# A change to a kernel

A Trainium2 kernel in Tile. Each change is traced through the code before it is run; then its result is given, and at the end why.

## The inputs

From the reference program:

~~~python
D_MODEL = 2048
BATCH = 1
SEQ = 512
DEPTH = 1
ATTN_WIDTH = D_MODEL // 2
HEAD_DIM_ATTN = 128
N_HEADS_ATTN = ATTN_WIDTH // HEAD_DIM_ATTN
DILATION_PATTERNS = ((128, 1), (512, 4), (2048, 16))
RET_WIDTH = D_MODEL // 2
N_HEADS_RET = 4
RET_V_DIM = RET_WIDTH // N_HEADS_RET
RET_QK_DIM = RET_V_DIM // 2
RET_CHUNK = 128
MIX_WIDTH = ATTN_WIDTH + RET_WIDTH
IN_SPLIT_SIZES = (ATTN_WIDTH, ATTN_WIDTH, ATTN_WIDTH, ATTN_WIDTH,
                  N_HEADS_RET * RET_QK_DIM, N_HEADS_RET * RET_QK_DIM, RET_WIDTH, RET_WIDTH)
IN_PROJ_WIDTH = sum(IN_SPLIT_SIZES)
IN_SPLIT_IDX = tuple(int(i) for i in np.cumsum(IN_SPLIT_SIZES)[:-1])
NORM_EPS = 1e-6
MASK_VALUE = -1e30
kernel_name = "hybrid_dilated_attn_retention_encoder"
_drawn_inputs = setup_inputs
def setup_inputs(seed: int = 0) -> dict:
    key = jax.random.key(seed)
    ks = jax.random.split(key, 10)
    f32 = jnp.float32
    x = jax.random.normal(ks[0], (BATCH, SEQ, D_MODEL), f32)
    c = jax.random.normal(ks[1], (BATCH, D_MODEL), f32)
    norm_gain = 1.0 + 0.02 * jax.random.normal(ks[2], (DEPTH, D_MODEL), f32)
    w_ada = 0.5 * D_MODEL ** -0.5 * jax.random.normal(ks[3], (DEPTH, D_MODEL, 3 * D_MODEL), f32)
    b_ada = 0.02 * jax.random.normal(ks[4], (DEPTH, 3 * D_MODEL), f32)
    w_in = D_MODEL ** -0.5 * jax.random.normal(ks[5], (DEPTH, D_MODEL, IN_PROJ_WIDTH), f32)
    w_out = MIX_WIDTH ** -0.5 * jax.random.normal(ks[6], (DEPTH, MIX_WIDTH, D_MODEL), f32)
    gamma = 1.0 - jnp.exp2(-5.0 - jnp.arange(N_HEADS_RET, dtype=f32))
    base_logit = jnp.log(gamma) - jnp.log1p(-gamma)
    ret_decay_logit_f = base_logit[None] + 0.1 * jax.random.normal(ks[7], (DEPTH, N_HEADS_RET), f32)
    ret_decay_logit_b = base_logit[None] + 0.1 * jax.random.normal(ks[8], (DEPTH, N_HEADS_RET), f32)
    final_gain = 1.0 + 0.02 * jax.random.normal(ks[9], (D_MODEL,), f32)
    return {"x": x, "c": c, "norm_gain": norm_gain, "w_ada": w_ada, "b_ada": b_ada,
            "w_in": w_in, "w_out": w_out, "ret_decay_logit_f": ret_decay_logit_f,
            "ret_decay_logit_b": ret_decay_logit_b, "final_gain": final_gain}
def setup_inputs(seed=0):
    import zlib
    import numpy as np
    out = dict(_drawn_inputs(seed))
    spreads = {}
    factors = {'norm_gain': 8.0, 'b_ada': 3.662, 'final_gain': 2.789}
    for name, (base, spread) in spreads.items():
        noise = np.random.default_rng([zlib.crc32(name.encode()), seed]).standard_normal(out[name].shape)
        drawn = base * np.exp(spread * noise) if base else spread * noise
        out[name] = __import__('jax').numpy.asarray(drawn.astype(out[name].dtype))
    for name, factor in factors.items():
        out[name] = (out[name] * factor).astype(out[name].dtype)
    return out
~~~

## The kernel

This version passes the check below.

~~~python
import math
from contextlib import ExitStack
import concourse.bass as bass
import concourse.tile as tile
from concourse import mybir
from concourse.masks import make_identity
from concourse._compat import with_exitstack
F32 = mybir.dt.float32
F32R = mybir.dt.float32r
I32 = mybir.dt.int32
AF = mybir.ActivationFunctionType
ALU = mybir.AluOpType
AX = mybir.AxisListType
PSUM = bass.MemoryType.PSUM
P = 128
D = 2048
S = 512
NT = S // P
NK = D // P
HD = 128
N_HEADS_A = 8
N_HEADS_R = 4
RET_V = 256
EPS = 1e-6
SLOPES = [2.0 ** (-8.0 * (h + 1.0) / N_HEADS_A) for h in range(N_HEADS_A)]
SCALE = HD ** -0.5
MASK = -1e30
TW = 2 * S - P
OFF = S - P
OFF_QA, OFF_KA, OFF_VA, OFF_ZA = 0, 1024, 2048, 3072
OFF_QR, OFF_KR, OFF_VR, OFF_ZR = 4096, 4608, 5120, 6144
UC = 256
CHUNKS = [1, 2, 2, 3, 4, 4]
N_PERSIST = 2
RAW, WB, LOOK, EB, YB = 3, 3, 2, 1, 20
@with_exitstack
def trunk_kernel(ctx, tc, x, c, norm_gain, w_ada, b_ada, w_in, w_out, dec_f, dec_b, final_gain, out):
    nc = tc.nc
    x2, o2 = x[0], out[0]
    wi, wo, wa = w_in[0], w_out[0], w_ada[0]
    const = ctx.enter_context(tc.tile_pool(name="const", bufs=1))
    wp = ctx.enter_context(tc.tile_pool(name="wp", bufs=2))
    psP = ctx.enter_context(tc.tile_pool(name="psP", bufs=4, space=PSUM))
    ps_scope = ExitStack()
    psA = ps_scope.enter_context(tc.tile_pool(name="psA", bufs=3, space=PSUM))
    psM = ps_scope.enter_context(tc.tile_pool(name="psM", bufs=1, space=PSUM))
    small = ctx.enter_context(tc.tile_pool(name="small", bufs=8))
    def bank(pool, nm):
        return pool.tile([P, 512], F32, tag="b", name=nm)
    def f32(ap):
        return ap.bitcast(F32)
    def raw_tile():
        return wp.tile([P, 1024], F32, tag="raw", name="raw", bufs=RAW)
    def rsqrt_mean(dst, ss, inv_n, n):
        ms = small.tile([P, 4], F32, tag="ms", name="ms")
        nc.vector.tensor_scalar(ms[:, :n], ss, inv_n, EPS, op0=ALU.mult, op1=ALU.add)
        nc.gpsimd.tensor_tensor(dst, ms[:, :n], mhalf[:, :n], op=ALU.pow)
    def mm3(o, lh, ll, rh, rl, start, stop):
        nc.tensor.matmul(o, lh, rh, start=start, stop=False, skip_group_check=True)
        nc.tensor.matmul(o, lh, rl, start=False, stop=False, skip_group_check=True)
        nc.tensor.matmul(o, ll, rh, start=False, stop=stop, skip_group_check=True)
    c_row = const.tile([NK, P], F32, name="c_row")
    nc.sync.dma_start(c_row, c.rearrange("b (k p) -> (b k) p", p=P))
    hp_scope = ExitStack()
    hp = hp_scope.enter_context(tc.tile_pool(name="hp", bufs=1, side="right"))
    hh = [hp.tile([P, S], F32R, name=f"hh{k}") for k in range(NK)]
    hl = [hp.tile([P, S], F32R, name=f"hl{k}") for k in range(NK)]
    xn_scope = ExitStack()
    xp = xn_scope.enter_context(tc.tile_pool(name="xp", bufs=1, side="right"))
    aap = xn_scope.enter_context(tc.tile_pool(name="aap", bufs=2, side="right"))
    ident = const.tile([P, P], F32, name="ident")
    make_identity(nc, ident)
    ones = const.tile([P, P], F32, name="ones")
    nc.gpsimd.memset(ones, 1.0)
    mhalf = const.tile([P, 4], F32, name="mhalf")
    nc.gpsimd.memset(mhalf, -0.5)
    mln2 = const.tile([P, 1], F32, name="mln2")
    nc.gpsimd.memset(mln2, -math.log(2.0))
    ps0 = bank(psM, "ps0")
    nc.tensor.transpose(ps0[:, 0:NK], c_row, ident[0:NK, 0:NK])
    ct = const.tile([P, NK], F32, name="ct")
    ce = const.tile([P, NK], F32, name="ce")
    nc.scalar.activation(ce, ps0[:, 0:NK], AF.Exp, scale=-1.0)
    nc.vector.tensor_scalar_add(ce, ce, 1.0)
    nc.vector.reciprocal(ce, ce)
    nc.vector.tensor_tensor(ct, ps0[:, 0:NK], ce, op=ALU.mult)
    av = const.tile([P, NK], F32, name="av")
    sv = const.tile([P, NK], F32, name="sv")
    md = const.tile([P, 2 * NK], F32, name="md")
    def ada_pieces(k0, nk):
        n = nk * P
        acc = aap.tile([P, 2, 4 * P], F32, tag="aacc", name="aacc")
        npc = max(1, 1024 // (2 * n))
        def piece(kr, npc):
            raw = aap.tile([P, 1024], F32, tag="araw", name="araw", bufs=4)
            rv = raw[:, : npc * 2 * n].rearrange("p (a b f) -> p a b f", a=npc, b=2)
            src = wa[kr * P : (kr + npc) * P, 0 : 2 * D].rearrange(
                "(a p) (b f) -> p a b f", p=P, b=2
            )[:, :, :, k0 * P : k0 * P + n]
            if npc == 1:
                nc.sync.dma_start(rv[:, 0], src[:, 0])
            else:
                for b in range(2):
                    nc.sync.dma_start(rv[:, :, b], src[:, :, b])
            for a in range(npc):
                if kr + a == 0:
                    nc.vector.tensor_scalar_mul(acc[:, :, :n], rv[:, a], ct[:, 0:1])
                else:
                    nc.vector.scalar_tensor_tensor(
                        acc[:, :, :n], rv[:, a], ct[:, kr + a : kr + a + 1], acc[:, :, :n],
                        op0=ALU.mult, op1=ALU.add,
                    )
        def sums():
            ks = slice(k0, k0 + nk)
            for b in range(2):
                ps = bank(psM, "psm")
                for j in range(nk):
                    nc.tensor.transpose(ps[:, j * P : (j + 1) * P], acc[:, b, j * P : (j + 1) * P], ident)
                for j in range(nk):
                    junk = aap.tile([P, P], F32, tag="junk", name="junk")
                    col = b * NK + k0 + j
                    nc.scalar.activation(
                        junk, ps[:, j * P : (j + 1) * P], AF.Identity, accum_out=md[:, col : col + 1]
                    )
            nc.vector.tensor_tensor(sv[:, ks], md[:, ks], bg[:, ks], op=ALU.add)
            sl = slice(NK + k0, NK + k0 + nk)
            nc.vector.tensor_tensor(av[:, ks], md[:, sl], bg[:, sl], op=ALU.add)
            nc.vector.tensor_tensor(av[:, ks], av[:, ks], bg[:, 32 + k0 : 32 + k0 + nk], op=ALU.mult)
        def make_h(k):
            ps = bank(psM, "psx")
            for t in range(NT):
                nc.tensor.transpose(ps[:, t * P : (t + 1) * P], xn[t][:, k * P : (k + 1) * P], ident)
            tmp = aap.tile([P, S], F32, tag="ht", name="ht")
            for dst in (hh[k], tmp):
                nc.scalar.activation(
                    dst, ps, AF.Identity, scale=av[:, k : k + 1], bias=sv[:, k : k + 1]
                )
            nc.vector.tensor_tensor(hl[k], tmp, f32(hh[k]), op=ALU.subtract)
        return (
            [(lambda kr=kr: piece(kr, npc)) for kr in range(0, NK, npc)]
            + [sums]
            + [(lambda k=k: make_h(k)) for k in range(k0, k0 + nk)]
        )
    nxt = ada_pieces(0, CHUNKS[0])
    for f in nxt[: -1 - CHUNKS[0]]:
        f()
    bg_row = const.tile([48, P], F32, name="bg_row")
    nc.sync.dma_start(bg_row[0:32, :], b_ada[:, 0 : 2 * D].rearrange("b (k p) -> (b k) p", p=P))
    nc.sync.dma_start(bg_row[32:48, :], norm_gain.rearrange("b (k p) -> (b k) p", p=P))
    dec = const.tile([P, 8], F32, name="dec")
    nc.tensor.transpose(ps0[:, 64:112], bg_row, ident[0:48, 0:48])
    bg = const.tile([P, 48], F32, name="bg")
    nc.vector.tensor_copy(bg, ps0[:, 64:112])
    nc.vector.tensor_scalar_add(bg[:, 16:32], bg[:, 16:32], 1.0)
    ssx = const.tile([P, NT, 2], F32, name="ssx")
    rsx = const.tile([P, NT], F32, name="rsx")
    xn = []
    cuts = [(0, 1024, D)] * (NT - 1) + [(0, 1536, D)]
    for t in range(NT):
        xt = xp.tile([P, D], F32, name=f"xt{t}")
        for a, b in zip(cuts[t], cuts[t][1:]):
            nc.sync.dma_start(xt[:, a:b], x2[t * P : (t + 1) * P, a:b])
        xn.append(xt)
    for t in range(NT):
        for h, (a, b) in enumerate(zip(cuts[t], cuts[t][1:])):
            sq = aap.tile([P, 1536], F32, tag="sq", name="sq", bufs=1)
            nc.scalar.activation(sq[:, : b - a], xn[t][:, a:b], AF.Square, accum_out=ssx[:, t, h : h + 1])
        ms = small.tile([P, 2], F32, tag="ms2", name="ms2", bufs=2)
        nc.vector.tensor_scalar(ms[:, 0:1], ssx[:, t, 0:1], 1.0 / D, EPS, op0=ALU.mult, op1=ALU.add)
        nc.vector.scalar_tensor_tensor(
            ms[:, 1:2], ssx[:, t, 1:2], 1.0 / D, ms[:, 0:1], op0=ALU.mult, op1=ALU.add
        )
        nc.gpsimd.tensor_tensor(rsx[:, t : t + 1], ms[:, 1:2], mhalf[:, 0:1], op=ALU.pow)
        for a, b in ((0, 256), (256, 1024), (1024, D)) if t == NT - 1 else ((0, D),):
            nc.vector.tensor_scalar_mul(xn[t][:, a:b], xn[t][:, a:b], rsx[:, t : t + 1])
    for f in nxt[-1 - CHUNKS[0] :]:
        f()
    dec = const.tile([P, 8], F32, name="dec")
    nc.sync.dma_start(dec[:, 0:4], dec_f[0:1, :].to_broadcast([P, 4]))
    nc.sync.dma_start(dec[:, 4:8], dec_b[0:1, :].to_broadcast([P, 4]))
    dlt = const.tile([P, TW], F32, name="dlt")
    lcn = const.tile([P, TW], F32, name="lcn")
    lg = const.tile([P, 8], F32, name="lg")
    nlg = const.tile([P, 8], F32, name="nlg")
    def table_pieces(scratch):
        V = nc.vector
        t2 = scratch[:, 0:TW]
        tf = scratch[:, TW : 2 * TW]
        ti = tf.bitcast(I32)
        def p0():
            nc.gpsimd.iota(ti, pattern=[[1, TW]], base=-OFF, channel_multiplier=-1)
            V.tensor_copy(dlt, ti)
            nc.scalar.activation(lcn, dlt, AF.Abs)
        def p1():
            V.tensor_single_scalar(t2, lcn, 256.0, op=ALU.is_le)
            V.tensor_single_scalar(lcn, lcn, 64.0, op=ALU.is_le)
        def p2():
            V.tensor_single_scalar(ti, ti, 15, op=ALU.bitwise_and)
            V.scalar_tensor_tensor(lcn, ti, 0.0, lcn, op0=ALU.is_equal, op1=ALU.add)
        def p3():
            V.tensor_single_scalar(ti, ti, 3, op=ALU.bitwise_and)
            V.scalar_tensor_tensor(t2, ti, 0.0, t2, op0=ALU.is_equal, op1=ALU.mult)
        def p4():
            V.tensor_tensor(lcn, lcn, t2, op=ALU.add)
            V.tensor_scalar(t2, lcn, 2.0, math.log(2.0), op0=ALU.is_equal, op1=ALU.mult)
        def p5():
            V.tensor_scalar(tf, lcn, 3.0, math.log(3.0), op0=ALU.is_equal, op1=ALU.mult)
            V.tensor_tensor(t2, t2, tf, op=ALU.add)
        def p6():
            V.tensor_scalar(tf, lcn, 0.0, MASK, op0=ALU.is_equal, op1=ALU.mult)
            V.tensor_tensor(lcn, t2, tf, op=ALU.add)
        def p7():
            e8 = small.tile([P, 8], F32, tag="e8", name="e8", bufs=1)
            z8 = small.tile([P, 8], F32, tag="z8", name="z8", bufs=1)
            q8 = small.tile([P, 8], F32, tag="q8", name="q8", bufs=1)
            nc.scalar.activation(e8, dec, AF.Abs)
            nc.scalar.activation(e8, e8, AF.Exp, scale=-1.0)
            V.tensor_scalar_add(z8, e8, 2.0)
            V.reciprocal(z8, z8)
            V.tensor_tensor(z8, z8, e8, op=ALU.mult)
            V.tensor_tensor(q8, z8, z8, op=ALU.mult)
            V.memset(lg, 1.0 / 19.0)
            for n in range(17, 0, -2):
                V.tensor_tensor(lg, lg, q8, op=ALU.mult)
                V.tensor_scalar_add(lg, lg, 1.0 / n)
            V.tensor_tensor(lg, lg, z8, op=ALU.mult)
            V.tensor_single_scalar(e8, dec, 0.0, op=ALU.min)
            V.scalar_tensor_tensor(lg, lg, -2.0, e8, op0=ALU.mult, op1=ALU.add)
            V.tensor_scalar_mul(nlg, lg, -1.0)
        return [p0, p1, p2, p3, p4, p5, p6, p7]
    yp = ctx.enter_context(tc.tile_pool(name="yp", bufs=YB))
    ytiles = [None] * NK
    def y_new(k):
        ytiles[k] = yp.tile([P, S], F32, tag="y", name=f"y{k}")
        return ytiles[k]
    queue = []
    pending = []
    def conv(src, n):
        hi = wp.tile([P, 512], F32R, tag="whi", name="whi", bufs=WB)
        lo = wp.tile([P, 512], F32R, tag="wlo", name="wlo", bufs=WB)
        dh, dl = hi[:, :n], lo[:, :n]
        if len(src.shape) == 3:
            dh = dh.rearrange("p (k f) -> p k f", k=src.shape[1])
            dl = dl.rearrange("p (k f) -> p k f", k=src.shape[1])
        nc.scalar.copy(dh, src)
        nc.vector.tensor_tensor(dl, src, f32(dh), op=ALU.subtract)
        return hi, lo
    def shared_conv(c0s, k0, nk):
        m = len(c0s)
        lo_c = min(c0s)
        st = {}
        def cv(j):
            if "raw" not in st:
                raw = raw_tile()
                rv = raw[:, : nk * m * UC].rearrange("p (k f) -> p k f", k=nk)
                nc.sync.dma_start(
                    rv,
                    wi[k0 * P : (k0 + nk) * P, lo_c : lo_c + m * UC].rearrange("(k p) f -> p k f", p=P),
                )
                st["raw"] = rv
            off = (c0s[j] - lo_c) // UC
            if nk == 1:
                if off // 2 not in st:
                    a, b = off // 2 * 512, min(off // 2 * 512 + 512, m * UC)
                    st[off // 2] = conv(st["raw"][:, 0, a:b], b - a)
                w = st[off // 2]
                o = off % 2 * UC
                return w[0][:, o : o + UC], w[1][:, o : o + UC]
            return conv(st["raw"][:, :, off * UC : (off + 1) * UC], nk * UC)
        return [(lambda j=j: cv(j)) for j in range(m)]
    def run_queue():
        while queue:
            f = queue.pop(0)
            if f is None:
                return
            f()
    def feed(item):
        pending.append((item, item["conv"]()))
        if len(pending) > LOOK:
            flush_one()
    def flush_one():
        item, wt = pending.pop(0)
        item["mm"](wt)
        run_queue()
    def flush():
        while pending:
            flush_one()
    def unit_items(mode, c0, k0, nk, pss, start, stop, post, cvf=None):
        items = []
        hold = {}
        ks = list(range(k0, k0 + nk))
        for a in range(0, nk, 2):
            kk = ks[a : a + 2]
            def cv(a=a, kk=kk):
                if a % 4 == 0:
                    m = min(4, nk - a)
                    raw = raw_tile()
                    nc.sync.dma_start(
                        raw[:, : m * UC].rearrange("p (k f) -> p k f", k=m),
                        wi[(k0 + a) * P : (k0 + a + m) * P, c0 : c0 + UC].rearrange(
                            "(k p) f -> p k f", p=P
                        ),
                    )
                    hold["raw"] = raw
                return conv(hold["raw"][:, (a % 4) * UC : (a % 4 + len(kk)) * UC], len(kk) * UC)
            def mm(wt, kk=kk, last=(a + 2 >= nk)):
                if "ps" not in hold:
                    hold["ps"] = pss()
                ps = hold["ps"]
                wh = wt[0].rearrange("p (k f) -> p k f", f=UC)
                wl = wt[1].rearrange("p (k f) -> p k f", f=UC)
                if mode == "T":
                    for ft in range(2):
                        fs = slice(ft * P, (ft + 1) * P)
                        for j, k in enumerate(kk):
                            mm3(
                                ps[ft], wh[:, j, fs], wl[:, j, fs], hh[k], hl[k],
                                start and k == k0, stop and k == k0 + nk - 1,
                            )
                else:
                    for t in range(NT):
                        o = ps[t // 2][:, (t % 2) * UC : (t % 2 + 1) * UC]
                        ts = slice(t * P, (t + 1) * P)
                        for j, k in enumerate(kk):
                            mm3(
                                o, hh[k][:, ts], hl[k][:, ts], wh[:, j, :], wl[:, j, :],
                                start and k == k0 and t % 2 == 0, stop and k == k0 + nk - 1,
                            )
                if last:
                    post(ps)
            items.append({"conv": cvf or cv, "mm": mm})
        return items
    pools = {}
    cur = {}
    def split(hi, lo, src, scale=1.0):
        nc.scalar.activation(hi, src, AF.Copy, scale=scale)
        if scale == 1.0:
            nc.vector.tensor_tensor(lo, src, f32(hi), op=ALU.subtract)
        else:
            nc.vector.scalar_tensor_tensor(lo, src, scale, f32(hi), op0=ALU.mult, op1=ALU.subtract)
    def ev_split(key, scale, g):
        def ev(srcs):
            for i in range(2):
                h = pools["w"].tile([P, 512], F32R, tag=f"{key}h{i}", name=f"{key}h{i}", bufs=1)
                l = pools["w"].tile([P, 512], F32R, tag=f"{key}l{i}", name=f"{key}l{i}", bufs=1)
                split(h, l, srcs[i], scale)
                cur[f"{key}h{i}", g], cur[f"{key}l{i}", g] = h, l
        return ev
    def ev_v(g):
        def ev(srcs):
            h = pools["w"].tile([P, NT, UC], F32R, tag="vh", name="vh", bufs=2)
            l = pools["w"].tile([P, NT, UC], F32R, tag="vl", name="vl", bufs=2)
            for i in range(2):
                split(
                    h[:, 2 * i : 2 * i + 2, :].rearrange("p t f -> p (t f)"),
                    l[:, 2 * i : 2 * i + 2, :].rearrange("p t f -> p (t f)"),
                    srcs[i],
                )
            cur["vh", g], cur["vl", g] = h, l
        return ev
    def ev_z(g):
        def ev(srcs):
            for i in range(2):
                s = pools["w"].tile([P, 512], F32, tag=f"g{i}", name=f"g{i}", bufs=2)
                e = pools["w"].tile([P, 512], F32, tag="e", name="e", bufs=EB)
                nc.scalar.activation(s, srcs[i], AF.Exp, bias=mln2)
                nc.scalar.activation(e, srcs[i], AF.Abs)
                nc.scalar.activation(e, e, AF.Tanh, scale=0.5)
                nc.vector.scalar_tensor_tensor(s, s, 0.5, srcs[i], op0=ALU.min, op1=ALU.mult)
                nc.vector.scalar_tensor_tensor(s, e, 1.0, s, op0=ALU.add, op1=ALU.mult)
                cur[f"g{i}", g] = s
        return ev
    def pair_units(g):
        return {
            "q": ("T", OFF_QA + g * UC, ev_split("q", SCALE, g)),
            "k": ("T", OFF_KA + g * UC, ev_split("k", 1.0, g)),
            "v": ("N", OFF_VA + g * UC, ev_v(g)),
            "z": ("T", OFF_ZA + g * UC, ev_z(g)),
        }
    def attention(hd, i2):
        st = {}
        def begin():
            for n in ("qh", "ql", "kh", "kl", "g"):
                st[n] = cur[f"{n}{i2}", hd // 2]
            st["vh"], st["vl"] = cur["vh", hd // 2], cur["vl", hd // 2]
            wk = pools["w"]
            ad = wk.tile([P, TW], F32, tag="tab", name="ad", bufs=1)
            nc.scalar.activation(ad, dlt, AF.Abs, scale=SLOPES[hd])
            nc.vector.tensor_tensor(ad, lcn, ad, op=ALU.subtract)
            st["ad"] = ad
            st["pth"] = wk.tile([P, NT, S], F32R, tag="pth", name="pth", bufs=1)
            st["ptl"] = wk.tile([P, NT, S], F32R, tag="ptl", name="ptl", bufs=1)
        def scores(tiles):
            wk = pools["w"]
            pts = []
            for i in tiles:
                qs = slice(i * P, (i + 1) * P)
                sp = bank(psA, "sp")
                mm3(sp, st["qh"][:, qs], st["ql"][:, qs], st["kh"], st["kl"], True, True)
                pt = wk.tile([P, S], F32, tag="p", name="pt", bufs=2)
                nm = small.tile([P, 1], F32, tag="nm", name="nm")
                den = small.tile([P, 1], F32, tag="den", name="den")
                nc.vector.tensor_tensor_reduce(
                    pt, sp, st["ad"][:, OFF - P * i : OFF - P * i + S], -1.0, 3.0e38, ALU.add, ALU.min, nm
                )
                nc.scalar.activation(pt, pt, AF.Exp, scale=-1.0, bias=nm, accum_out=den)
                pts.append((pt, den))
            for pt, den in pts:
                nc.vector.reciprocal(den, den)
                nc.vector.tensor_scalar_mul(pt, pt, den)
            st["p"] = list(zip(tiles, pts))
        def trans():
            for i, (pt, den) in st["p"]:
                qs = slice(i * P, (i + 1) * P)
                tp_ = bank(psA, "tp")
                for j in range(NT):
                    nc.tensor.transpose(tp_[:, j * P : (j + 1) * P], pt[:, j * P : (j + 1) * P], ident)
                tv = tp_.rearrange("p (j t) -> p j t", j=NT)
                nc.scalar.copy(st["pth"][:, :, qs], tv)
                nc.vector.tensor_tensor(
                    st["ptl"][:, :, qs], tv, f32(st["pth"][:, :, qs]), op=ALU.subtract
                )
        def pv():
            op = bank(psA, "op")
            es = slice(i2 * P, (i2 + 1) * P)
            for j in range(NT):
                mm3(
                    op, st["vh"][:, j, es], st["vl"][:, j, es],
                    st["pth"][:, j, :], st["ptl"][:, j, :], j == 0, j == NT - 1,
                )
            nc.vector.tensor_tensor(y_new(hd), op, st["g"], op=ALU.mult)
        return [
            begin, lambda: scores((0, 1)), None, None, trans, lambda: scores((2, 3)), None, None,
            trans, None, None, pv, None,
        ]
    def retention(r, i2, part="all"):
        st = {}
        def begin():
            for n in ("qh", "ql", "kh", "kl"):
                st[n] = cur[f"{n}{i2}", 10 + r // 2]
            st["vh"], st["vl"] = cur["vh", 20 + r], cur["vl", 20 + r]
            wk = pools["w"]
            dt = wk.tile([P, TW], F32, tag="tab", name="dt", bufs=1)
            nc.vector.tensor_scalar_mul(dt, dlt, lg[:, r : r + 1])
            nc.vector.scalar_tensor_tensor(
                dt, dlt, nlg[:, 4 + r : 5 + r], dt, op0=ALU.mult, op1=ALU.min
            )
            nc.scalar.activation(dt, dt, AF.Exp)
            nc.vector.scalar_tensor_tensor(dt, dlt, 0.0, dt, op0=ALU.is_equal, op1=ALU.add)
            st["dt"] = dt
            st["pth"] = wk.tile([P, NT, S], F32R, tag="pth", name="pth", bufs=1)
            st["ptl"] = wk.tile([P, NT, S], F32R, tag="ptl", name="ptl", bufs=1)
            st["ss"] = small.tile([P, 4], F32, tag="ss", name="ss")
            st["ops"] = []
        def scores(tiles):
            wk = pools["w"]
            for j in tiles:
                js = slice(j * P, (j + 1) * P)
                sp = bank(psA, "sp")
                mm3(sp, st["kh"][:, js], st["kl"][:, js], st["qh"], st["ql"], True, True)
                pt = wk.tile([P, S], F32, tag="p", name="pt", bufs=2)
                nc.vector.tensor_tensor(pt, sp, st["dt"][:, OFF - P * j : OFF - P * j + S], op=ALU.mult)
                nc.scalar.copy(st["pth"][:, j, :], pt)
                nc.vector.tensor_tensor(st["ptl"][:, j, :], pt, f32(st["pth"][:, j, :]), op=ALU.subtract)
        def pv(b):
            op = bank(psA, "op")
            st["ops"].append(op)
            for i in (2 * b, 2 * b + 1):
                o = op[:, (i % 2) * RET_V : (i % 2 + 1) * RET_V]
                ts = slice(i * P, (i + 1) * P)
                for j in range(NT):
                    mm3(
                        o, st["pth"][:, j, ts], st["ptl"][:, j, ts], st["vh"][:, j, :], st["vl"][:, j, :],
                        j == 0 and i % 2 == 0, j == NT - 1,
                    )
                sc = pools["w"].tile([P, RET_V], F32, tag="yn", name="sc", bufs=2)
                nc.scalar.activation(sc, o, AF.Square, accum_out=st["ss"][:, i : i + 1])
            if b == 1:
                st["rs"] = small.tile([P, 4], F32, tag="rs", name="rs")
                rsqrt_mean(st["rs"], st["ss"], 1.0 / RET_V, 4)
        def fin():
            tps = [bank(psA, "tp") for _ in range(2)]
            for i in range(NT):
                o = st["ops"][i // 2][:, (i % 2) * RET_V : (i % 2 + 1) * RET_V]
                gsrc = cur[f"g{i // 2}", 20 + r][:, (i % 2) * RET_V : (i % 2 + 1) * RET_V]
                yn = pools["w"].tile([P, RET_V], F32, tag="yn", name="yn", bufs=2)
                nc.vector.scalar_tensor_tensor(
                    yn, o, st["rs"][:, i : i + 1], gsrc, op0=ALU.mult, op1=ALU.mult
                )
                for f in range(2):
                    nc.tensor.transpose(
                        tps[f][:, i * P : (i + 1) * P], yn[:, f * P : (f + 1) * P], ident
                    )
            for f in range(2):
                y = y_new(8 + 2 * r + f)
                if f:
                    nc.scalar.copy(y, tps[f])
                else:
                    nc.vector.tensor_copy(y, tps[f])
        first = [
            begin, lambda: scores((0, 1)), None, lambda: scores((2, 3)), None, None,
            lambda: pv(0), None, lambda: pv(1), None,
        ]
        return first, [fin, None]
    pu = [pair_units(g) for g in range(4)]
    ph1 = [pu[0][n] for n in "qkvz"] + [pu[1][n] for n in "qkvz"] + [pu[2][n] for n in "qkvz"]
    NU = len(ph1)
    persist = [[bank(psP, "pp") for _ in range(2)] for u in range(N_PERSIST)]
    accs = {}
    begun = set()
    keep_now = {}
    GROUPS = [[0], [1], [2, 6, 10], [3, 7, 11], [4, 8], [5, 9]]
    ORDER = [u for g in GROUPS for u in g]
    for u in range(N_PERSIST, NU):
        accs[u] = [yp.tile([P, 512], F32, tag="y", name=f"acc{u}_{i}") for i in range(2)]
    k0 = 0
    for ci, nk in enumerate(CHUNKS):
        lastc = ci == len(CHUNKS) - 1
        nxt = []
        if not lastc:
            n2 = CHUNKS[ci + 1]
            parts = [min(4, n2 - i) for i in range(0, n2, 4)]
            for i, p in enumerate(parts):
                nxt += ada_pieces(k0 + nk + sum(parts[:i]), p)
        if lastc:
            xn_scope.close()
            wk_scope = ExitStack()
            pools["w"] = wk_scope.enter_context(tc.tile_pool(name="wk", bufs=1))
            nxt = table_pieces(pools["w"].tile([P, NT * S], F32, tag="pth", name="tabs", bufs=1))
        items = []
        order = ORDER
        if (len(CHUNKS) - 1 - ci) % 2:
            order = order[::-1]
        if lastc:
            order = list(range(NU))
        cvs = {}
        if nk <= 2:
            for g in GROUPS:
                per = 4 // nk
                for i in range(0, len(g), per):
                    part = g[i : i + per]
                    for u, f in zip(part, shared_conv([ph1[u][1] for u in part], k0, nk)):
                        cvs[u] = f
        loose = [u for u in order if u >= N_PERSIST]
        kept, keep_now = keep_now, {} if lastc else {loose[-1]: None}
        for u in order:
            mode, c0, ev = ph1[u]
            def post(ps, u=u, ev=ev):
                if u in keep_now:
                    keep_now[u] = ps
                    return
                if u >= N_PERSIST:
                    for i in range(2):
                        if u not in begun:
                            nc.scalar.copy(accs[u][i], ps[i])
                        else:
                            nc.vector.tensor_tensor(accs[u][i], accs[u][i], ps[i], op=ALU.add)
                    begun.add(u)
                if lastc:
                    src = accs[u] if u >= N_PERSIST else ps
                    if u < 4:
                        ev(src)
                    else:
                        queue.append(lambda: ev(src))
                    if u % 4 == 3:
                        for i in range(2):
                            queue.extend(attention(2 * (u // 4) + i, i))
            if u < N_PERSIST:
                pss = lambda u=u: persist[u]
                start, stop = ci == 0, lastc
            elif u in kept:
                pss = lambda u=u, kept=kept: kept[u]
                start, stop = False, u not in keep_now
            else:
                pss = lambda: [bank(psA, "pw") for _ in range(2)]
                start, stop = True, u not in keep_now
            items += unit_items(mode, c0, k0, nk, pss, start, stop, post, cvs.get(u))
        done = 0
        for n, it in enumerate(items):
            feed(it)
            upto = min(len(nxt), n + 1 if lastc else (len(nxt) * (n + 1) + len(items) - 1) // len(items))
            for f in nxt[done:upto]:
                f()
            done = upto
        flush()
        k0 += nk
    ps_scope.close()
    psA = ctx.enter_context(tc.tile_pool(name="psB", bufs=4, space=PSUM))
    held = []
    def whole(mode, c0, post):
        def pss():
            while len(held) > 1:
                f = queue.pop(0)
                if f is not None:
                    f()
            held.append(c0)
            return [bank(psP, "pp") for _ in range(2)]
        for it in unit_items(mode, c0, 0, NK, pss, True, True, post):
            feed(it)
    def run_unit(unit, after=()):
        mode, c0, ev = unit
        def post(ps):
            def evac():
                ev(ps)
                held.pop(0)
            queue.append(evac)
            queue.extend(after)
        whole(mode, c0, post)
    def heads(g):
        return attention(2 * g, 0) + attention(2 * g + 1, 1)
    run_unit(pu[3]["v"])
    run_unit(pu[3]["z"])
    run_unit(pu[3]["q"])
    run_unit(pu[3]["k"], heads(3))
    rq = [("T", OFF_QR + i * UC, ev_split("q", 1.0, 10 + i)) for i in range(2)]
    rk = [("T", OFF_KR + i * UC, ev_split("k", SCALE, 10 + i)) for i in range(2)]
    rv = [("N", OFF_VR + i * UC, ev_v(20 + i)) for i in range(4)]
    rz = [("N", OFF_ZR + i * UC, ev_z(20 + i)) for i in range(4)]
    ra = [retention(r, r % 2) for r in range(4)]
    run_unit(rv[0])
    run_unit(rz[0])
    run_unit(rq[0])
    run_unit(rk[0], ra[0][0] + ra[0][1])
    run_unit(rv[1])
    run_unit(rz[1], ra[1][0] + ra[1][1])
    run_unit(rv[2])
    run_unit(rq[1])
    run_unit(rk[1], ra[2][0])
    run_unit(rz[2], ra[2][1])
    run_unit(rv[3], ra[3][0])
    run_unit(rz[3], ra[3][1])
    def out_items(c0, n, pss, post):
        items = []
        hold = {}
        per = 1024 // n
        for k in range(0, NK, 512 // n):
            kk = list(range(k, k + 512 // n))
            def cv(kk=kk):
                if kk[0] % per == 0:
                    raw = raw_tile()
                    nc.sync.dma_start(
                        raw.rearrange("p (k f) -> p k f", k=per),
                        wo[kk[0] * P : (kk[0] + per) * P, c0 : c0 + n].rearrange("(k p) f -> p k f", p=P),
                    )
                    hold["raw"] = raw
                return conv(hold["raw"][:, (kk[0] % per) * n : (kk[0] % per) * n + 512], 512)
            def mm(wt, kk=kk):
                if "ps" not in hold:
                    hold["ps"] = pss()
                wh = wt[0].rearrange("p (k f) -> p k f", f=n)
                wl = wt[1].rearrange("p (k f) -> p k f", f=n)
                for t in range(NT):
                    ts = slice(t * P, (t + 1) * P)
                    for j, k in enumerate(kk):
                        o, st_ = hold["ps"][t]
                        mm3(
                            o, yh[k][:, ts], yl[k][:, ts], wh[:, j, :], wl[:, j, :],
                            k == 0 and st_, k == NK - 1,
                        )
                if kk[-1] == NK - 1:
                    post([o for o, _ in hold["ps"]])
            items.append({"conv": cv, "mm": mm})
        return items
    def post_g(dg, outs):
        for t in range(NT):
            queue.extend([lambda t=t: finish(t, dg * 512, 512, outs[t], dg), None])
    yh, yl = [], []
    g0 = out_items(0, 512, lambda: [(bank(psP, "po"), True) for _ in range(NT)], lambda o: post_g(0, o))
    first = g0[:LOOK]
    wts = [it["conv"]() for it in first]
    flush()
    hp_scope.close()
    opA = ctx.enter_context(tc.tile_pool(name="opA", bufs=1, side="right"))
    for k in range(NK):
        yh.append(opA.tile([P, S], F32R, name=f"yh{k}"))
        yl.append(opA.tile([P, S], F32R, name=f"yl{k}"))
    def ysplit(k):
        nc.scalar.copy(yh[k], ytiles[k])
        nc.vector.tensor_tensor(yl[k], ytiles[k], f32(yh[k]), op=ALU.subtract)
    for k in range(4):
        ysplit(k)
    pending.extend(zip(first, wts))
    ny = 4
    for it in g0[LOOK:]:
        if not queue:
            break
        feed(it)
        first.append(it)
        ysplit(ny)
        ny += 1
    while queue:
        run_queue()
    wk_scope.close()
    opB = ctx.enter_context(tc.tile_pool(name="opB", bufs=1))
    res = []
    for t in range(NT):
        res.append(opB.tile([P, D], F32, name=f"res{t}"))
    fbc = opB.tile([P, D], F32, name="fbc")
    ssf = opB.tile([P, NT, 5], F32, name="ssf")
    sst = opB.tile([P, NT], F32, name="sst")
    rsf = opB.tile([P, NT], F32, name="rsf")
    def load_res(t):
        nc.sync.dma_start(res[t], x2[t * P : (t + 1) * P, :])
    def load_fg():
        nc.sync.dma_start(fbc, final_gain.rearrange("(a d) -> a d", a=1).to_broadcast([P, D]))
    gb = {}
    def gate_pieces(h):
        st = {}
        def piece(kr):
            if kr == 0:
                st["acc"] = opB.tile([P, 512], F32, tag="gacc", name="gacc", bufs=2)
                st["row"] = opB.tile([1, 512], F32, tag="grow", name="grow", bufs=1)
                nc.sync.dma_start(st["row"], b_ada[0:1, 2 * D + h * 512 : 2 * D + (h + 1) * 512])
            a = st["acc"]
            raw = opB.tile([P, 1024], F32, tag="graw", name="graw", bufs=2)
            nc.sync.dma_start(
                raw.rearrange("p (a f) -> p a f", a=2),
                wa[kr * P : (kr + 2) * P, 2 * D + h * 512 : 2 * D + (h + 1) * 512].rearrange(
                    "(a p) f -> p a f", p=P
                ),
            )
            for i in range(2):
                rv_ = raw[:, i * 512 : (i + 1) * 512]
                if kr + i == 0:
                    nc.vector.tensor_scalar_mul(a, rv_, ct[:, 0:1])
                else:
                    nc.vector.scalar_tensor_tensor(
                        a, rv_, ct[:, kr + i : kr + i + 1], a, op0=ALU.mult, op1=ALU.add
                    )
        def row():
            nc.vector.tensor_tensor(st["acc"][0:1, :], st["acc"][0:1, :], st["row"], op=ALU.add)
        def total():
            ps = bank(psP if h in (1, 3) else psA, "psg")
            nc.tensor.matmul(ps, ones, st["acc"], start=True, stop=True)
            gb[h] = opB.tile([P, 512], F32, tag="gbc", name="gbc", bufs=2)
            nc.scalar.copy(gb[h], ps)
        return [(lambda kr=kr: piece(kr)) for kr in range(0, NK, 2)] + [row], total
    def finish(t, c0, n, ps, slot):
        cs = slice(c0, c0 + n)
        gsl = gb[c0 // 512][:, c0 % 512 : c0 % 512 + n]
        tmp = opB.tile([P, 512], F32, tag="otmp", name="otmp", bufs=3)
        nc.vector.tensor_tensor(tmp[:, :n], ps, gsl, op=ALU.mult)
        nc.vector.tensor_tensor(res[t][:, cs], res[t][:, cs], tmp[:, :n], op=ALU.add)
        nc.scalar.activation(tmp[:, :n], res[t][:, cs], AF.Square, accum_out=ssf[:, t, slot : slot + 1])
        nc.vector.tensor_tensor(res[t][:, cs], res[t][:, cs], fbc[:, cs], op=ALU.mult)
    def store(t):
        nc.vector.reduce_sum(sst[:, t : t + 1], ssf[:, t, :], axis=AX.X)
        rsqrt_mean(rsf[:, t : t + 1], sst[:, t : t + 1], 1.0 / D, 1)
        for j, (eng, q) in enumerate(
            ((nc.vector, nc.sync), (nc.scalar, nc.scalar), (nc.vector, nc.sync), (nc.gpsimd, nc.gpsimd))
        ):
            v = res[t][:, j * 512 : (j + 1) * 512]
            if eng is nc.scalar:
                nc.scalar.activation(v, v, AF.Copy, scale=rsf[:, t : t + 1])
            else:
                eng.tensor_scalar_mul(v, v, rsf[:, t : t + 1])
            q.dma_start(o2[t * P : (t + 1) * P, j * 512 : (j + 1) * 512], v)
    def run_items(items, side):
        done = 0
        for n, it in enumerate(items):
            feed(it)
            upto = min(len(side), (len(side) * (n + 1) + len(items) - 1) // len(items))
            for f in side[done:upto]:
                f()
            done = upto
    side = [lambda k=k: ysplit(k) for k in range(ny, NK)]
    gate = [gate_pieces(dg) for dg in range(4)]
    ld = [lambda t=t: load_res(t) for t in range(NT)] + [load_fg]
    def last_load(k, i):
        if i == 0:
            raw = raw_tile()
            nc.sync.dma_start(
                raw.rearrange("p (k f) -> p k f", k=4),
                wo[k * P : (k + 4) * P, 1792:2048].rearrange("(k p) f -> p k f", p=P),
            )
            gb["raw"] = raw
        raw = gb["raw"]
        hi = yp.tile([P, 512], F32R, tag="y", name="lhi")
        lo = yp.tile([P, 512], F32R, tag="y", name="llo")
        nc.scalar.copy(hi, raw[:, i * 512 : (i + 1) * 512])
        nc.vector.tensor_tensor(lo, raw[:, i * 512 : (i + 1) * 512], f32(hi), op=ALU.subtract)
        keep.append((hi.rearrange("p (k f) -> p k f", k=2), lo.rearrange("p (k f) -> p k f", k=2)))
    keep = []
    ll = [lambda k=k, i=i: last_load(k, i) for k in range(0, NK, 4) for i in range(2)]
    mix = [f for pair in zip(gate[0][0], ld + [None] * 4) for f in pair if f is not None]
    sides = [
        side + mix + gate[1][0][:3] + [gate[0][1]],
        gate[1][0][3:] + gate[2][0][:3] + [gate[1][1]] + gate[2][0][3:6],
        gate[2][0][6:] + gate[3][0][:3] + [gate[2][1]] + gate[3][0][3:] + ll[:2] + [gate[3][1]],
        ll[2:],
    ]
    run_items(g0[len(first):], sides[0])
    for dg in (1, 2):
        own = psP if dg == 2 else psA
        run_items(
            out_items(
                dg * 512, 512, lambda own=own: [(bank(own, "po"), True) for _ in range(NT)],
                lambda o, dg=dg: post_g(dg, o),
            ),
            sides[dg],
        )
    def halves():
        b = [bank(psA, "po") for _ in range(2)]
        return [(b[t // 2][:, (t % 2) * 256 : (t % 2 + 1) * 256], t % 2 == 0) for t in range(NT)]
    def post3(outs):
        for t in range(NT):
            queue.extend([lambda t=t: finish(t, 1536, 256, outs[t], 3), None])
    run_items(out_items(1536, 256, halves, post3), sides[3])
    flush()
    while queue:
        run_queue()
    for t in range(NT):
        ts = slice(t * P, (t + 1) * P)
        ps = bank(psP, "po")[:, :256]
        for k in range(NK):
            wh, wl = keep[k // 2]
            mm3(ps, yh[k][:, ts], yl[k][:, ts], wh[:, k % 2, :], wl[:, k % 2, :], k == 0, k == NK - 1)
        finish(t, 1792, 256, ps, 4)
        store(t)
_INS = ["x", "c", "norm_gain", "w_ada", "b_ada", "w_in", "w_out",
        "ret_decay_logit_f", "ret_decay_logit_b", "final_gain"]
def kernel(**inputs):
    import numpy as _np
    import concourse.bacc as _bacc
    import concourse.tile as _tile
    from concourse import mybir as _mybir
    from concourse.bass_utils import run_bass_kernel_spmd as _run
    nc = _bacc.Bacc("TRN2", target_bir_lowering=False, num_devices=1)
    arrays, args = {}, []
    for name in _INS:
        a = _np.ascontiguousarray(inputs[name])
        arrays[f"in_{name}_dram"] = a
        args.append(nc.dram_tensor(f"in_{name}_dram", a.shape, _mybir.dt.from_np(a.dtype), kind="ExternalInput").ap())
    args.append(nc.dram_tensor("out_0_dram", (1, S, D), F32, kind="ExternalOutput").ap())
    with _tile.TileContext(nc) as tc:
        trunk_kernel(tc, *args)
    r = _run(nc, [arrays], core_ids=[0])
    return r.results[0]["out_0_dram"]
~~~

## The check

Each version is built for the chip and then run in the instruction-level simulator with its race detector on. The run must end, and the outputs must be finite and agree with the reference within bounds. A version can fail by a data race, a semaphore race, a deadlock, NaN or inf, wrong values, a read of memory that it has not written, or a refusal by the build. The simulator fills memory that was never written with NaN and refuses most reads of bytes that still belong to an earlier tile. Tile gives a tile its slot at its first write; tiles of one tag take their slots in the order in which the code first writes them, while other ready work may be reordered; a deadlock over slots is found when the kernel is built.

## Change 1, to the kernel above

~~~diff
--- before.py
+++ after.py
@@ -30,7 +30,7 @@
 OFF_QA, OFF_KA, OFF_VA, OFF_ZA = 0, 1024, 2048, 3072
 OFF_QR, OFF_KR, OFF_VR, OFF_ZR = 4096, 4608, 5120, 6144
 UC = 256
-CHUNKS = [1, 2, 2, 3, 4, 4]
+CHUNKS = [1, 2, 3, 4, 4, 2]
 N_PERSIST = 2
 RAW, WB, LOOK, EB, YB = 3, 3, 2, 1, 20
 @with_exitstack
~~~

### Trace

1. One hunk. `CHUNKS` goes from `[1, 2, 2, 3, 4, 4]` to `[1, 2, 3, 4, 4, 2]`. It feeds `nk` and `k0` of the phase-1 loop, the sizes given to `ada_pieces`, the choice of `shared_conv` (`if nk <= 2`), the number of items in each chunk, the `raw`/`whi`/`wlo` tags of `wp`, and the pacing of `nxt` and `queue`.

2. Are all K tiles covered? 1+2+3+4+4+2 = 16 = `NK`, with k0 = 0, 1, 3, 6, 10, 14. There are still six chunks, so the parity `(len(CHUNKS) - 1 - ci) % 2` gives each index the same direction as before. `keep_now` and `kept` still join neighbouring chunks by `loose[-1]`, and the next chunk starts from the reversed end. For ci=4 (even distance 1) the order is reversed, so its last unit above 1 is 2. The last chunk runs 0, 1, 2, and takes u=2 from `kept`. This closes.

3. Shapes. `ada_pieces` for nk=3: n=384, `npc = max(1, 1024 // 768)` = 1, `raw[:, :768]`. For nk=4: n=512, 1024 columns. Both fit `araw`. `unit_items` with nk=3 has a=0 (two tiles) and a=2 (one tile); raw takes 3*256 = 768 columns. No tile grows, so no space question arises.

4. The last chunk now has nk=2, so `if nk <= 2` is true for it. `per = 4 // 2` = 2 cuts `GROUPS` into [0], [1], [2,6], [10], [3,7], [11], [4,8], [5,9]. The column offsets are adjacent (OFF_VA and OFF_VA+256 for units 2 and 6), so each pair loads 4*256 = 1024 columns, which fits `raw`. The contents are right.

5. How long do those shared tiles live? `st["raw"] = rv` is filled by the first unit of a pair and read by `conv(st["raw"][:, :, off * UC : ...])` of the second. With `order = ORDER` a pair is consecutive. But the last chunk sets `order = list(range(NU))`. Each unit has one item (`range(0, 2, 2)`), so the convs run:
 - u0: raw A, done at once. u1: raw B, done at once.
 - u2: raw C, still needed by u6.
 - u3: raw D, needed by u7.
 - u4: raw E, needed by u8.
 - u5: raw F, needed by u9.
 `RAW` is 3. At F the live tiles are C, D and E: all three slots are taken.

6. Can the conv of u6 run ahead of F and free C? It does `nc.scalar.copy(dh, src)` into a new `whi` tile. Tiles of one tag get their first write in code order. The `whi` of u5 comes before that of u6, and its first write reads raw F. So F's DMA waits for C's release; C's release waits for u6's copy and subtraction; u6's `whi` waits for u5's `whi`; and that waits for F. The cycle does not depend on timing, and `WB` = 3 does not matter: it is the order within the tag that binds. Freed slots A and B were already taken by D and E, so no fourth slot exists.

7. Did an earlier chunk already meet this? For ci=0 (nk=1, `per` 4) and ci=1 (nk=2, `per` 2) the order is ORDER or its reverse. There u2,u6 then u10 are neighbours, so at most one shared tile is pending a second reader. Those chunks close, and the cycle belongs to the last chunk alone.

8. The table pacing in the last chunk. `upto` is n+1, so p0 to p7 follow items 0 to 7. Unit 3 is item 3. `feed` of item 5 makes `len(pending) > LOOK` and flushes item 3; its `post` evaluates `ev` and extends `queue` with `attention(0, 0)`; `run_queue()` at once runs `begin` and `scores((0, 1))`. Only p0 to p4 have been issued. `begin` does `nc.vector.tensor_tensor(ad, lcn, ad, op=ALU.subtract)` with `lcn` still the count 0 to 3: p6, which writes log-count plus `MASK`, comes later in code. Head 0 would be unmasked and weighted wrongly. With nk=4 unit 3 ended at item 7 and was flushed at item 9, after p7. This is a second, separate fault: wrong values, were the program to run.

9. Does `tabs` in the single `pth` slot add a cycle? The first `pth` write is in `trans`, run at feed 7, after p6 at item 6, the last user of `scratch`. That closes.

10. Weighing. The slot cycle of step 6 holds on every schedule and is met when the kernel is built, before any value exists. The early read of `lcn` in step 8 would give finite wrong values, but only in a run that the build does not reach. The forecast is a deadlock over the `raw` slots between units 5 and 6 of the last chunk.

Verdict before the run: it deadlocks (chance of passing: 2 in 100).

### Result

The version deadlocked.

~~~text
DeadlockException: Deadlock detected!
Tile ad_3117 (needed by I-3118, InstActivation from kernel.py::388) is waiting for a slot of tag 'tab' of pool 'wk' (bufs=1); all of that tag's slots are held by ad_2825.
Tile raw_2789 (needed by I-2790, InstDMACopy from kernel.py::256) is waiting for a slot of tag 'raw' (without tag= or offset=, a tile's tag is its name) of pool 'wp' (bufs=3); all of that tag's slots are held by raw_2693, raw_2721, raw_2749.
Tile qh0_3416 (needed by I-3418, InstActivation from kernel.py::336) is waiting for a slot of tag 'qh0' (without tag= or offset=, a tile's tag is its name) of pool 'wk' (bufs=1); all of that tag's slots are held by qh0_2711.
Tile qh1_3420 (needed by I-3422, InstActivation from kernel.py::336) is waiting for a slot of tag 'qh1' (without tag= or offset=, a tile's tag is its name) of pool 'wk' (bufs=1); all of that tag's slots are held by qh1_2715.
If the tiles on a line above must be live at the same time, raise bufs= for their tag or give some of them another tag.
  line 835, in kernel: with _tile.TileContext(nc) as tc:
~~~

## Trying a fix

Step 6 found this cycle: the held raw_2693, raw_2721 and raw_2749 are its C, D and E, and raw_2789 is F. The last chunk needs per-unit loads in its natural order. Step 8's early read of `lcn` needs the table pieces issued sooner.

~~~diff
--- before.py
+++ after.py
@@ -535,5 +535,5 @@
             order = list(range(NU))
         cvs = {}
-        if nk <= 2:
+        if nk <= 2 and not lastc:
             for g in GROUPS:
                 per = 4 // nk
@@ -579,5 +579,5 @@
         for n, it in enumerate(items):
             feed(it)
-            upto = min(len(nxt), n + 1 if lastc else (len(nxt) * (n + 1) + len(items) - 1) // len(items))
+            upto = min(len(nxt), 2 * n + 2 if lastc else (len(nxt) * (n + 1) + len(items) - 1) // len(items))
             for f in nxt[done:upto]:
                 f()
~~~

In the last chunk each item now loads two K tiles, 512 columns, into its own `raw` and reads them within one conv, so no slot waits for a later unit. Two pieces per item put p0 to p7 behind items 0 to 3, before `feed` of item 5 runs `begin`. The queue keeps its order but is longer when phase 1 ends; `whole` drains it before the third unit takes its banks. That longer tail is the remaining risk, and it looks small. Chance of passing: 90 in 100.

The patched version passed the check.

The run confirms that the two hunks together pass; the patched version was not run on a chip. The patch cures the fault: no raw tile of the last chunk awaits a later unit. It gives up that chunk's sharing, with twelve loads instead of eight. The first hunk was not run without the `upto` hunk, so step 8's fault rests on the code and not on a run. `RAW` = 4 would also break the cycle of step 6, since F would have a slot beside C, D and E; it was not run, and its space is unchecked.

## Why change 1 failed

The rule comes from the check's text: one tag's tiles are first written in the order of the code, so a tile still needed by a later unit keeps its slot while the units before that one ask for theirs.

Before the change the last chunk had `nk` = 4, so each unit loaded its own raw. The chunks that did share used `ORDER` or its reverse, which keeps sharers adjacent.

On a chip. The build stops while the instructions are being ordered, so no program exists and nothing reaches a chip.

The trace in hindsight. Steps 5 and 6 decided it, and the forecast of a deadlock was right.

Step 2 is false in "For ci=4 (even distance 1)": (6 - 1 - 4) % 2 = 1, which is odd, and that is why the order is reversed.

Step 8's second fault, `begin` reading `lcn` after p4 only, was never shown by a run, as the build stopped first. In the patched version all eight pieces are issued by the end of item 3, ahead of `begin` at the `feed` of item 5.

To carry over. When a chunk size changes which loader a pass uses, check that pass's visiting order against the sharing: count the shared tiles still awaiting a second reader against the tag's `bufs`. Recheck too any side work paced by item count, such as the table pieces.
